# A change to a kernel

A Trainium2 kernel in raw Bass. Each change is traced through the code before it is run; then its result is given, and at the end why.

## The inputs

From the reference program:

~~~python
D_MODEL = 1024
BATCH = 1
SEQ = 512
DEPTH = 1
DEC_BATCH = 1
DEC_SEQ = 64
PAST_LEN = 256
CHUNK = 64
QBLOCK = 128
HEAD_DIM = 64
H_SPARSE = D_MODEL // 256
H_STICK = (3 * D_MODEL) // 512
H_DIFF = (3 * D_MODEL) // 512
DIFF_QK = HEAD_DIM // 2
W_SPARSE = H_SPARSE * HEAD_DIM
W_STICK = H_STICK * HEAD_DIM
W_DIFF = H_DIFF * HEAD_DIM
MIX_WIDTH = W_SPARSE + W_STICK + W_DIFF
N_IDX_HEADS = 8
IDX_DIM = 64
TOPK_MAX = 256
N_EXPERTS = 64
TOP_K = 8
D_EXPERT = D_MODEL // 8
EXPERT_GROUP = 8
ROUTED_SCALE = 2.5
RMS_EPS = 1e-6
PROJ_SIZES = (W_SPARSE, W_SPARSE, W_SPARSE, N_IDX_HEADS * IDX_DIM, IDX_DIM, N_IDX_HEADS,
              W_STICK, W_STICK, W_STICK, W_DIFF, W_DIFF, W_DIFF)
PROJ_SPLITS = tuple(sum(PROJ_SIZES[:i + 1]) for i in range(len(PROJ_SIZES) - 1))
D_PROJ = sum(PROJ_SIZES)
kernel_name = 'hybrid_streaming_encoder_dsa_stick_diff_moe_step'
_drawn_inputs = setup_inputs
def setup_inputs(seed: int = 0) -> dict:
    key = jax.random.key(seed)
    ks = jax.random.split(key, 23)
    def nrm(k, shape, scale=1.0):
        return jax.random.normal(k, shape, jnp.float32) * scale
    d, f, e = D_MODEL, D_EXPERT, N_EXPERTS
    return {
        'x_prompt': nrm(ks[0], (BATCH, SEQ, d)),
        'x_sample': nrm(ks[1], (DEC_BATCH, DEC_SEQ, d)),
        'cache_sparse_kv': nrm(ks[2], (DEPTH, DEC_BATCH, PAST_LEN, 2, H_SPARSE, HEAD_DIM)),
        'cache_sparse_kidx': nrm(ks[3], (DEPTH, DEC_BATCH, PAST_LEN, IDX_DIM)),
        'cache_stick_kv': nrm(ks[4], (DEPTH, DEC_BATCH, PAST_LEN, 2, H_STICK, HEAD_DIM)),
        'cache_diff_kv': nrm(ks[5], (DEPTH, DEC_BATCH, PAST_LEN, 2, H_DIFF, HEAD_DIM)),
        'c_prompt': nrm(ks[6], (BATCH, d)),
        'c_sample': nrm(ks[7], (DEC_BATCH, d)),
        'w_ada': nrm(ks[8], (DEPTH, d, 6 * d), 0.5 * d ** -0.5),
        'b_ada': nrm(ks[9], (DEPTH, 6 * d), 0.02),
        'w_in': nrm(ks[10], (DEPTH, d, D_PROJ), d ** -0.5),
        'w_out': nrm(ks[11], (DEPTH, MIX_WIDTH, d), MIX_WIDTH ** -0.5),
        'lam_diff': nrm(ks[12], (DEPTH, 4, DIFF_QK), 0.1),
        'subln_diff': 1.0 + nrm(ks[13], (DEPTH, HEAD_DIM), 0.02),
        'w_router': nrm(ks[14], (DEPTH, d, e), d ** -0.5),
        'b_router': nrm(ks[15], (DEPTH, e), 0.01),
        'w_e_gate': nrm(ks[16], (DEPTH, e, d, f), d ** -0.5),
        'w_e_up': nrm(ks[17], (DEPTH, e, d, f), d ** -0.5),
        'w_e_down': nrm(ks[18], (DEPTH, e, f, d), f ** -0.5),
        'w_s_gate': nrm(ks[19], (DEPTH, d, f), d ** -0.5),
        'w_s_up': nrm(ks[20], (DEPTH, d, f), d ** -0.5),
        'w_s_down': nrm(ks[21], (DEPTH, f, d), f ** -0.5),
        'g_final': 1.0 + nrm(ks[22], (d,), 0.02),
    }
def setup_inputs(seed=0):
    import zlib
    import numpy as np
    out = dict(_drawn_inputs(seed))
    spreads = {}
    factors = {'cache_stick_kv': 2.892, 'subln_diff': 5.39, 'g_final': 2.827}
    for name, (base, spread) in spreads.items():
        noise = np.random.default_rng([zlib.crc32(name.encode()), seed]).standard_normal(out[name].shape)
        drawn = base * np.exp(spread * noise) if base else spread * noise
        out[name] = __import__('jax').numpy.asarray(drawn.astype(out[name].dtype))
    for name, factor in factors.items():
        out[name] = (out[name] * factor).astype(out[name].dtype)
    return out
~~~

## The kernel

This version passes the check below. Parts that the changes do not touch are left out, as marked.

~~~python
from contextlib import ExitStack
import concourse.bass as bass
from concourse import mybir
F32 = mybir.dt.float32
F32R = mybir.dt.float32r
ALU = mybir.AluOpType
ACT = mybir.ActivationFunctionType
P = 128
D = 1024
KD = D // P
N_PROMPT, N_SAMPLE, PAST = 512, 64, 256
NT = N_PROMPT + N_SAMPLE
HALF = NT // 2
# ... lines 14 to 16 left out
H_A, H_B, H_C = 4, 6, 6
# ... lines 18 to 39 left out
TILES = ([("ki", 0), ("wi", 0)] + [("qi", i) for i in range(4)]
         + [(n, i) for n in ("qa", "ka", "va") for i in range(2)]
         + [(n, i) for n in ("qb", "kb", "vb", "qc", "kc", "vc") for i in range(3)])
N_IN = len(TILES)
SLOT = {"ki": 0, "qi": 1, "qa": 6, "ka": 8, "qb": 10, "kb": 13, "qc": 0, "kc": 3}
ROWS = ("ki", "wi", "ka", "va", "kb", "vb", "kc", "vc")
# ... lines 46 to 50 left out
def make_schedule():
    tile = {n: i for i, n in enumerate(TILES)}
    s = []
    ada = iter(range(4, 12))
    def project(names):
        for k in names:
# ... lines 57 to 62 stand in the diff
    for t in (1, 2, 3, 4):
        for h in range(N_IDX):
            s.append(("score", t, h))
        s.append(("topk", t))
# ... lines 67 to 83 stand in the diff
            if i >= 2:
                s.append(("pv",) + units[i - 2])
            if fill and i % 2 == 1:
                project([fill.pop(0)])
        for k in fill:
            project([k])
    softmax_units([("a", h, t) for t in (1, 2, 3, 4, 0) for h in range(H_A)], TILES[21:27])
    s += [("cache", "c", 0), ("cache", "c", 1)]
    units = [("b", h, j) for h in range(H_B) for j in (3, 2, 1, 0)] \
        + [("s", par, j) for par in (0, 1) for j in (2, 1, 0)]
    v_tiles = list(TILES[27:])
    for i in range(len(units) + 2):
        if i % 2 and v_tiles:
            project([v_tiles.pop(0)])
        if i < len(units):
            s.append(("z",) + units[i])
        if 1 <= i <= len(units):
            s.append(("sp",) + units[i - 1])
# ... lines 102 to 109 stand in the diff
SCHEDULE = make_schedule()
STEP_AT = {step: i for i, step in enumerate(SCHEDULE)}
class Ring:
# ... lines 113 to 122 left out
    def bank(self, key):
        return self.at[key][0]
    def wait_free(self, eng, key):
        b, before, _ = self.at[key]
        if before:
            eng.wait_ge(self.free[b], before)
    def wait_full(self, eng, key, fill=1):
        b, _, fills = self.at[key]
        eng.wait_ge(self.full[b], fills + fill)
    def wait_taken(self, eng, key):
        b, before, _ = self.at[key]
        eng.wait_ge(self.free[b], before + 1)
# ... lines 135 to 138 left out
def build(nc, io):
    ctx = ExitStack()
    with ctx:
        def sb(name, shape, dt=F32, stack=ctx):
            return stack.enter_context(nc.sbuf_tensor(name, shape, dt))
        def sem(name):
            return ctx.enter_context(nc.semaphore(name))
        bank = [ctx.enter_context(nc.psum_tensor(f"bank{i}", [P, 512], F32)) for i in range(8)]
        x_spill = nc.dram_tensor("x_spill", (P, KD, NT), F32).ap()
        gate_rows = nc.dram_tensor("gate_rows", (N_EXPERTS, NT), F32).ap()
        resid = sb("resid", [P, KD, NT])
        h_hi = sb("h_hi", [P, KD, NT], F32R)
# ... lines 151 to 163 stand in the diff
        feat2 = ea("feat2", [P, 8, NT])
        o_t = ea("o_t", [P, KD, NT])
        v_t = ea("v_t", [P, 2, NT])
        pro = ExitStack()
        x_rows = sb("x_rows", [P, 2, D], F32, pro)
        sq = sb("sq", [P, 2, NT], F32, pro)
        hf = sb("hf", [P, 2, NT], F32, pro)
# ... lines 171 to 178 left out
        w_stage = ea("w_stage", [P, 4, KD, P])
        w_hi = ea("w_hi", [P, 2, KD, P], F32R)
        w_lo = ea("w_lo", [P, 2, KD, P], F32R)
# ... lines 182 to 231 left out
        consts = sem("consts")
        vec_in, lam_in, router_in = sem("vec_in"), sem("lam_in"), sem("router_in")
        vec_turned, vec_ready, silu_ready = sem("vec_turned"), sem("vec_ready"), sem("silu_ready")
        lam_dots, lam_exps = sem("lam_dots"), sem("lam_exps")
        x_in = [sem(f"x_in{i}") for i in range(2)]
        xt_full, xt_taken, spilled, resid_in = sem("xt_full"), sem("xt_taken"), sem("spilled"), sem("resid_in")
        sq_ready, sq_used, std_ready, rstd_ready = sem("sq_ready"), sem("sq_used"), sem("std_ready"), sem("rstd_ready")
        norm_ready, c_normed = sem("norm_ready"), sem("c_normed")
# ... lines 240 to 246 stand in the diff
        tr_full = [sem(f"tr_full{i}") for i in range(2)]
        tr_free = [sem(f"tr_free{i}") for i in range(2)]
        o_full, o_free = sem("o_full"), sem("o_free")
        cache_in, v_cache_in = sem("cache_in"), sem("v_cache_in")
        k_rows_out = [sem(f"k_rows_out{i}") for i in range(2)]
        rows_out = sem("rows_out")
        score_ready, picked = sem("score_ready"), sem("picked")
        bias_ready, exp_ready, p_ready = sem("bias_ready"), sem("exp_ready"), sem("p_ready")
        l_ready, capped, sp_ready, run_ready = sem("l_ready"), sem("capped"), sem("sp_ready"), sem("run_ready")
        av_done = sem("av_done")
        dve_step, act_step = sem("dve_step"), sem("act_step")
        r_full, r_taken, gates_ready, gates_turned, gates_copied, gates_out = (
            sem("r_full"), sem("r_taken"), sem("gates_ready"), sem("gates_turned"), sem("gates_copied"), sem("gates_out"))
        gu_in = [sem(f"gu_in{i}") for i in range(2)]
        d_in = sem("d_in")
        g_in = [sem(f"g_in{i}") for i in range(GROUP)]
        gu_hi_ready, gu_lo_ready, d_hi_ready, d_lo_ready = (
            sem("gu_hi_ready"), sem("gu_lo_ready"), sem("d_hi_ready"), sem("d_lo_ready"))
        au_full, sg_ready, gated, hid_ready = sem("au_full"), sem("sg_ready"), sem("gated"), sem("hid_ready")
        hid_hi_ready, hid_lo_ready, down_full, y_added = (
            sem("hid_hi_ready"), sem("hid_lo_ready"), sem("down_full"), sem("y_added"))
        fin_ready, y_full, y_taken = sem("fin_ready"), sem("y_full"), sem("y_taken")
        y_out = [sem(f"y_out{i}") for i in range(2)]
        qk = Ring(3, qk_full, qk_free)
        tr = Ring(2, tr_full, tr_free)
# ... lines 272 to 274 left out
        for step in SCHEDULE:
# ... lines 276 to 286 left out
            elif kind in ("pt", "cache"):
                tr.use(step)
            elif kind == "ada":
                tr.use(step, fills=0)
            if kind == "pv" or (kind == "av" and step[3] == 0):
                o_uses[step] = n_o
                n_o += 1
        score_bank, tr_bank, o_bank = bank[2:5], bank[5:7], bank[7]
        proj_no = {step[1]: i for i, step in enumerate(x for x in SCHEDULE if x[0] == "proj")}
        assert all(proj_no[i] == i for i in range(N_IN))
        N_SPLIT = N_IN + KD
        stage_order = [("ada", n) for n in range(16)]
        for step in SCHEDULE:
            if step[0] == "ada":
                stage_order += [("ada", 4 * step[1] + i) for i in range(4)]
            if step[0] == "proj":
                stage_order.append(("w", step[1]))
        stage_order += [("w", N_IN + i) for i in range(KD)]
        stage_no = {item: i for i, item in enumerate(stage_order)}
        stage_value, _v = {}, [0] * 4
# ... lines 307 to 325 stand in the diff
        unit_no = {st[1:]: i for st, i in index_of(("qk",)).items()}
        stick_no = {st[1:]: i for st, i in index_of(("z",)).items()}
# ... lines 328 to 351 left out
        last_a_qk = last_step(lambda x: x[0] == "qk" and x[1] == "a")
        def cache_blocks(g, part):
            nf = {"i": 1, "a": 2, "b": 3, "c": 3}[g]
            return [(f, t) for f in range(nf) for t in range(2)][4 * part:4 * part + 4]
        def stick_rows(key):
            return N_SAMPLE if key[0] == "s" and key[2] == 2 else P
        def stick_width(key):
# ... lines 359 to 368 stand in the diff
            g = nc.gpsimd
            n = 0 if first else 2
# ... lines 371 to 398 left out
        def _(sp):
            w_ada = io["w_ada"][0].rearrange("(k p) e -> p k e", p=P)
            w_in = io["w_in"][0].rearrange("(k p) e -> p k e", p=P)
# ... lines 402 to 408 stand in the diff
                if kind == "ada":
                    sp.dma_start(dst, w_ada[:, :, P * n:P * n + P]).then_inc(s, 16)
                elif n >= N_IN:
                    e = n - N_IN
                    sp.dma_start(dst, w_out[:, :, P * e:P * e + P]).then_inc(s, 16)
                elif n == 0:
                    c = COL["ki"]
                    for j in range(2):
                        sp.dma_start(dst[:, :, HD * j:HD * j + HD], w_in[:, :, c:c + HD]).then_inc(s, 16)
                else:
                    name, j = TILES[n]
                    c = COL[name] + P * j
                    sp.dma_start(dst, w_in[:, :, c:c + P]).then_inc(s, 16)
# ... lines 422 to 424 left out
            sp.wait_ge(resid_ready, 2 * KD)
            sp.dma_start(r_stage, io["w_router"][0].rearrange("(k p) n -> p k n", p=P)).then_inc(router_in, 16)
            sp.dma_start(b_rows[:, :], io["b_router"].broadcast_to([P, N_EXPERTS])).then_inc(router_in, 16)
            for m, name in enumerate(("w_s_gate", "w_s_up")):
                sp.dma_start(gu_stage[:, 0, m], io[name][0].rearrange("(k p) f -> p k f", p=P)).then_inc(gu_in[0], 16)
            def load_gate_up(g, e):
                if isinstance(g, int) and g == 0 and e == 0:
                    pass
                else:
                    sp.wait_ge(gu_lo_ready, g * GROUP + e)
# ... lines 435 to 437 left out
            def load_down(g):
                sp.wait_ge(d_lo_ready, g * KD + KD)
                sp.dma_start(d_stage[:, :, :], down[g]).then_inc(d_in, 16)
            load_gate_up(0, 0)
            sp.wait_ge(r_taken, 2)
            sp.dma_start(d_stage[:, 0, :], io["w_s_down"][0]).then_inc(d_in, 16)
# ... lines 444 to 462 left out
        def _(pool):
# ... lines 464 to 484 left out
            def load_cache(g):
# ... lines 486 to 491 left out
                before = {"a": ("cache", "i", 0), "b": ("cache", "a", 0), "c": ("cache", "b", 1)}[g]
                tr.wait_full(pool, before)
# ... lines 494 to 503 left out
            def store_rows(step):
# ... lines 505 to 508 left out
                for half in range(2):
                    tr.wait_taken(pool, step + (half,))
# ... lines 511 to 516 left out
                    src_p, src_s = v[:, 0:4, P * j:P * j + w], v[0:N_SAMPLE, 6, P * j:P * j + w]
                    s = rows_out
                pool.dma_start(out_p[name].rearrange("(t p) c -> p t c", p=P)[:, :, P * j:P * j + w], src_p)\
# ... lines 520 to 530 stand in the diff
                    load_cache("a")
                if step == ("cache", "a", 0):
                    load_cache("b")
                if step == ("cache", "c", 0):
                    load_cache("c")
                if step[0] == "max" and step[1] == "c" and step[3] == 0:
                    h = step[2]
                    if h >= 2:
                        for t in range(5):
                            qk.wait_taken(pool, ("c", h - 2, t, 1))
                    elif h == 0:
                        for u in range(H_A):
                            qk.wait_taken(pool, ("a", u, 0, 0))
                    nc.gpsimd.tensor_scalar(bias[:, h % 2, :], dist[:, :], -SLOPE_C[h] / SCALE_C, None, ALU.mult)\
                        .then_inc(bias_ready, 1)
            for m in range(2):
                qk.wait_full(pool, ("c", H_C - 1, 4, m))
# ... lines 548 to 561 left out
        def _(act):
            n_step = 0
            def chain(ins):
                nonlocal n_step
                n_step += 1
                ins.then_inc(act_step, 1)
                act.wait_ge(act_step, n_step)
            def squares(r, src):
# ... lines 570 to 572 left out
                        act.wait_ge(sq_used, m - 1)
                    nc.scalar.activation(sq[:, k % 2, :], src(k), ACT.Square).then_inc(sq_ready, 1)
                act.wait_ge(sq_used, KD * (r + 1))
# ... lines 576 to 586 stand in the diff
                    act.wait_ge(norm_ready, normed + k + 1)
                    for b, (a, z) in enumerate(((0, N_PROMPT), (N_PROMPT, NT))):
                        nc.scalar.activation(w[:, a:z], w[:, a:z], ACT.Identity, scale=mod[:, c + KD + k, b:b + 1],
                                             bias=mod[:, c + k, b:b + 1]).then_inc(hf_ready, 1)
                    act.wait_ge(hf_ready, affine + 2 * k + 2)
                    nc.scalar.copy(h_hi[:, k, :], w).then_inc(h_hi_ready, 1)
# ... lines 593 to 606 stand in the diff
                name, j = TILES[n]
                for b in range(2):
                    act.wait_ge(proj_full, 2 * n + b + 1)
                    if name in ("wi", "va", "vb", "vc"):
                        m = row_sources.index(n)
                        dst = v_t[:, m % 2, :]
                        if b == 0 and m >= 2:
                            for half in range(2):
                                tr.wait_full(act, ("rows", row_sources[m - 2], half))
                    else:
                        dst = feat(SLOT[name] + j)
                        if b == 0 and name in ("qc", "kc"):
                            qk.wait_full(act, last_score)
                    nc.scalar.activation(dst[:, HALF * b:HALF * b + HALF], bank[b][:, 0:HALF], ACT.Copy,
                                         scale=SCALE_A if name == "qb" else 1.0).then_inc(proj_taken, 1)
            def evacuate_rows(step):
# ... lines 623 to 641 left out
                tr.wait_full(act, key[0])
                nc.scalar.activation(dst[0], src[0][:, 0:4 * w].rearrange("p (t c) -> p t c", t=4), ACT.Copy,
                                     scale=scale).then_inc(tr_free[tr.bank(key[0])], 1)
                tr.wait_full(act, key[1])
                nc.scalar.activation(dst[1], src[1][0:N_SAMPLE, 0:w], ACT.Copy, scale=scale)\
# ... lines 647 to 656 stand in the diff
                elif kind == "cache":
                    g, part = key
                    tr.wait_full(act, step)
                    blocks = cache_blocks(g, part)
                    f0 = blocks[0][0]
                    nf = len(blocks) // 2
                    if part == 0 and g == "b":
                        qk.wait_full(act, last_score)
                    if part == 0 and g == "c":
                        qk.wait_full(act, last_a_qk[1:] + (0,))
                    nc.scalar.copy(cache_t[:, cache_slot(g), f0:f0 + nf, :],
                                   tr_bank[tr.bank(step)][:, 0:256 * nf].rearrange("p (f c) -> p f c", f=nf))\
                        .then_inc(tr_free[tr.bank(step)], 1)
                elif kind == "score":
# ... lines 671 to 673 left out
                    qk.wait_full(act, step)
# ... lines 675 to 678 left out
                elif kind == "max":
                    g, h, t = key
                    rows, n, u = tokens(t)[1], keys(t), unit_no[key]
                    for m in range(2 if g == "c" else 1):
                        qk.wait_taken(act, key + (m,))
# ... lines 684 to 686 left out
                elif kind == "pt":
                    g, h, t = key
                    rows, n, u = tokens(t)[1], keys(t), unit_no[key]
                    tr.wait_full(act, step)
# ... lines 691 to 702 left out
                    ins.then_inc(tr_free[tr.bank(step)], 1)
                elif kind == "z":
# ... lines 705 to 707 left out
                    chain(nc.scalar.activation(l, l, ACT.Exp))
                    nc.scalar.activation(l, l, ACT.Ln, bias=1.0).then_inc(l_ready, 1)
                elif kind == "acc":
                    rows, w, u = stick_rows(key), stick_width(key), stick_no[key]
                    qk.wait_full(act, key, 2)
                    if u >= 2:
# ... lines 714 to 719 stand in the diff
                nc.scalar.activation(sq[:, i % 2, :], o_t[:, MIX["c"] + i, :], ACT.Square).then_inc(sq_ready, 1)
                act.wait_ge(sq_used, KD + i + 1)
                act.wait_ge(rstd_ready, 1 + i)
                for b in range(2):
                    nc.scalar.activation(std[:, HALF * b:HALF * b + HALF], score_bank[b][:, 0:HALF], ACT.Sqrt,
                                         scale=1.0 / HD, bias=eps_col[:, 0:1]).then_inc(std_ready, 1)
            for k in range(KD):
                if k == 0:
                    act.wait_ge(proj_full, 2 * N_IN)
                if k >= MIX["c"]:
# ... lines 730 to 736 stand in the diff
                if k >= 2:
                    act.wait_ge(sq_used, m - 1)
                nc.scalar.activation(sg[:, k % 2, :], resid[:, k, :], ACT.Square).then_inc(sq_ready, 1)
            act.wait_ge(sq_used, 2 * KD + 3)
            for b in range(2):
                nc.scalar.activation(std[:, HALF * b:HALF * b + HALF], bank[b][:, 0:HALF], ACT.Sqrt,
                                     scale=1.0 / D, bias=eps_col[:, 0:1]).then_inc(std_ready, 1)
            act.wait_ge(router_in, 32)
            nc.scalar.copy(r_hi[:, :, :], r_stage).then_inc(r_taken, 1)
            def gu_high(s, loads):
                act.wait_ge(gu_in[s], loads)
                nc.scalar.copy(gu_hi[:, s], gu_stage[:, s]).then_inc(gu_hi_ready, 1)
            def down_high(n_d, d, q, n_e):
# ... lines 750 to 753 left out
                nc.scalar.copy(d_hi[:, d % 2, 0:n_e, :], d_stage[:, 0:n_e, P * d:P * d + P]).then_inc(d_hi_ready, 1)
# ... lines 755 to 808 left out
            for t in range(5):
# ... lines 810 to 812 left out
                for c in range(2):
                    m = 2 * t + c
                    act.wait_ge(y_full, m + 1)
                    nc.scalar.copy(y_acc_rows(t)[0:n, 512 * c:512 * c + 512], bank[2 + m % 4][0:n, :]).then_inc(y_taken, 1)
        @block.tensor
        def _(pe):
            mm = nc.tensor.matmul
            def three(out, hi_w, lo_w, hi_x, lo_x, first, last):
                mm(out, hi_w, hi_x, start=first, stop=False)
                mm(out, hi_w, lo_x, start=False, stop=False)
                return mm(out, lo_w, hi_x, start=False, stop=last)
            def halves(b):
                return slice(HALF * b, HALF * b + HALF)
            def mean_square(r, src, stat, width=KD):
                for k in range(width):
                    m = sq_base[r] + k
                    pe.wait_ge(sq_ready, m + 1)
                    for b in range(2):
                        ins = mm(bank[b][:, 0:HALF], stat, src[:, k % 2, halves(b)], start=(k == 0), stop=(k == width - 1))
                    ins.then_inc(sq_used, 1)
            def modulation(n):
# ... lines 834 to 849 stand in the diff
                            pe.wait_ge(proj_taken, 2 * (n - 1) + b + 1)
                    else:
                        pe.wait_ge(resid_ready, 2 * (n - 1 - N_IN) + b + 1)
                    for k in range(KD):
                        if b == 0 and n == 0:
# ... lines 855 to 861 stand in the diff
            pe.wait_ge(vec_in, 6 * 16)
            nc.tensor.transpose(bank[7][:, 0:73], vec_rows[0:73, :], ident[0:73, 0:73]).then_inc(vec_turned, 1)
            for t in range(5):
# ... lines 865 to 871 stand in the diff
                    m = 2 * t + c
                    if m >= 3:
                        pe.wait_ge(xt_taken, m - 2)
                    for i in range(4):
                        k = 4 * c + i
# ... lines 877 to 882 stand in the diff
            pe.wait_ge(std_ready, 2)
            def turn_rows(step):
# ... lines 885 to 889 left out
                tr.wait_free(pe, step + (0,))
# ... lines 891 to 894 left out
                tr.wait_free(pe, step + (1,))
# ... lines 896 to 899 left out
            def wait_cached(g):
                for part in range(2 if g in "bc" else 1):
                    tr.wait_taken(pe, ("cache", g, part))
            def wait_rows(name):
                for st in rows_steps:
                    if TILES[st[1]][0] == name:
                        for half in range(2):
                            tr.wait_taken(pe, st + (half,))
            def key_products(out, q, k_new, k_old, t, key_ready):
                c0, rows = tokens(t)
                if t < 4:
                    return mm(out[:, 0:keys(t)], q[:, c0:c0 + rows], k_new[:, 0:keys(t)], start=True, stop=True)
                mm(out[0:rows, 0:PAST], q[:, c0:c0 + rows], k_old, start=True, stop=True)
                return mm(out[0:rows, PAST:N_KEYS_S], q[:, c0:c0 + rows], k_new[:, N_PROMPT:NT], start=True, stop=True)
            for step in SCHEDULE:
                kind, key = step[0], step[1:]
                if kind == "proj":
# ... lines 917 to 922 stand in the diff
                    g, part = key
                    pe.wait_ge(cache_in, cache_value[g])
                    tr.wait_free(pe, step)
                    b = tr.bank(step)
                    for i, (f, t) in enumerate(cache_blocks(g, part)):
                        ins = nc.tensor.transpose(tr_bank[b][:, P * i:P * i + P], cache_rows[:, t, P * f:P * f + P], ident[:, :])
                    ins.then_inc(tr_full[b], 1)
                elif kind == "score":
# ... lines 931 to 935 left out
                    qk.wait_free(pe, step)
# ... lines 937 to 939 left out
                elif kind == "qk":
# ... lines 941 to 944 left out
                    if (g, h, t) == ("c", 0, 0):
                        wait_cached("c")
                        pe.wait_ge(proj_taken, 2 * N_IN)
                    w = HD if g == "a" else QK_C
                    for m in range(1 if g == "a" else 2):
# ... lines 950 to 952 left out
                        qk.wait_free(pe, k)
# ... lines 954 to 956 left out
                elif kind == "pt":
# ... lines 958 to 960 left out
                    tr.wait_free(pe, step)
# ... lines 962 to 1008 left out
                elif kind == "acc":
# ... lines 1010 to 1014 left out
                    add = dict(start=False, skip_group_check=True)
# ... lines 1016 to 1105 left out
            for t in range(5):
# ... lines 1107 to 1110 left out
                nc.tensor.transpose(bank[4 + t % 2][0:N_EXPERTS, 0:P], r_rows[:, t, 2, :], ident[:, :]).then_inc(gates_turned, 1)
# ... lines 1112 to 1136 left out
        def _(dve):
            v = nc.vector
            n_step = 0
            def chain(ins):
                nonlocal n_step
# ... lines 1142 to 1157 stand in the diff
                    if k < KD:
                        if k >= 2:
                            dve.wait_ge(h_lo_ready, inc + k - 1)
                        v.tensor_tensor(dst[:, k % 2, :], src[:, k, :], rstd[:, :], ALU.mult).then_inc(norm_ready, 1)
                    if k:
                        low(dst[:, (k - 1) % 2, :], k - 1, inc)
            def low(src, k, base):
                dve.wait_ge(h_hi_ready, base + k + 1)
                v.tensor_tensor(h_lo[:, k, :], src, h_hi[:, k, :].bitcast(F32), ALU.subtract).then_inc(h_lo_ready, 1)
            def invert_std(value):
                dve.wait_ge(std_ready, value)
# ... lines 1169 to 1183 stand in the diff
                    dve.wait_ge(xt_full, m + 1)
                    v.tensor_copy(o_t[:, 4 * c:4 * c + 4, c0:c0 + n],
                                  bank[2 + m % 3][:, 0:4 * n].rearrange("p (k t) -> p k t", k=4)).then_inc(xt_taken, 1)
            dve.wait_ge(consts, N_CONSTS)
            chain(v.scalar_tensor_tensor(out=dist[:, :], in0=dist[:, :], scalar=-1.0, in1=dist[:, :], op0=ALU.mult,
                                         op1=ALU.max))
            chain(v.memset(dist[0:CHUNK, 512 - CHUNK:512], -NEG))
            dve.wait_ge(lam_in, 16)
            for i in range(2):
                a = lam_rows[:, 2 * QK_C * i:2 * QK_C * i + QK_C]
                b = lam_rows[:, 2 * QK_C * i + QK_C:2 * QK_C * (i + 1)]
                v.tensor_tensor_reduce(out=a, in0=a, in1=b, scale=1.0, scalar=0.0, op0=ALU.mult, op1=ALU.add,
                                       accum_out=lam_dot[:, i:i + 1]).then_inc(lam_dots, 1)
# ... lines 1197 to 1209 stand in the diff
                    n, m, rows = keys(t), score_no[step], tokens(t)[1]
                    if m == 0:
                        for half in range(2):
                            tr.wait_taken(dve, ("rows", 1, half))
                    qk.wait_taken(dve, step)
# ... lines 1215 to 1232 left out
                elif kind == "max":
# ... lines 1234 to 1236 left out
                    if g == "a":
# ... lines 1238 to 1240 left out
                        if u >= 2:
                            qk.wait_taken(dve, unit_key[u - 2] + (0,))
# ... lines 1243 to 1296 left out
                elif kind == "sp":
# ... lines 1298 to 1305 left out
                    sp = sp_buf[0:rows, u % 3, :]
# ... lines 1307 to 1316 left out
                    if g == "b" and j in (1, 2):
# ... lines 1318 to 1322 left out
                        v.tensor_tensor(run[:, j - 1, P:w], sp[:, P:w], later, ALU.add).then_inc(run_ready, 1)
# ... lines 1324 to 1334 left out
            for i in range(3):
# ... lines 1336 to 1339 left out
                v.tensor_scalar(o, o, vec[:, 72:73], 1.0 - LAM_INIT, ALU.mult, ALU.mult).then_inc(c_normed, 1)
            for k in range(KD):
                low(o_t[:, k, :], k, KD)
            dve.wait_ge(resid_in, 16)
            for n in range(4, 12):
                tr.wait_taken(dve, ("ada", n))
# ... lines 1346 to 1352 stand in the diff
                    for a, z, stream in parts:
                        r = resid[:, e, a:z]
                        ins = v.scalar_tensor_tensor(out=r, in0=bank[b][:, a - HALF * b:z - HALF * b],
                                                     scalar=mod[:, 2 * KD + e, stream:stream + 1], in1=r,
                                                     op0=ALU.mult, op1=ALU.add)
# ... lines 1358 to 1360 left out
            v.tensor_tensor(r_lo[:, :, :], r_stage, r_hi[:, :, :].bitcast(F32), ALU.subtract).then_inc(r_taken, 1)
# ... lines 1362 to 1365 left out
            def down_low(n_d, d, n_e):
                dve.wait_ge(d_hi_ready, n_d + 1)
                v.tensor_tensor(d_lo[:, d % 2, 0:n_e, :], d_stage[:, 0:n_e, P * d:P * d + P],
                                d_hi[:, d % 2, 0:n_e, :].bitcast(F32), ALU.subtract).then_inc(d_lo_ready, 1)
# ... lines 1370 to 1392 left out
            def add_y(q, d, first):
                for b in range(2):
                    i = 2 * d + b
                    dve.wait_ge(down_full, q * 2 * KD + (i + 1))
                    y, part = y_acc[:, d, HALF * b:HALF * b + HALF], bank[4 + i % 4][:, 0:HALF]
# ... lines 1398 to 1495 left out
~~~

## The check

Each version is built for the chip and then run in the instruction-level simulator with its race detector on. The run must end, and the outputs must be finite and agree with the reference within bounds. A version can fail by a data race, a semaphore race, a deadlock, NaN or inf, wrong values, a read of memory that it has not written, or a refusal by the build. The simulator fills memory that was never written with NaN and refuses most reads of bytes that still belong to an earlier tile. The race detector takes semaphore waits and drains, with what follows from them, as order. Queue order serves between TensorE's matmuls and transposes, except in the row-tile case below; on another engine it does not order a compute instruction's write after an earlier compute instruction's read, whatever the distance. It also counts as data races, when nothing orders them, two engines on one PSUM bank and 32-partition quadrant, reads included; two matmuls from different row tiles of one tiling mode into one bank and quadrant; and two Pool instructions in which different Q7 cores both read or both write the same 16 partitions, the cores being counted from each operand's start partition. A wait on an engine's compute instruction covers its earlier compute instructions. Most reads of SBUF or PSUM bytes last written under another tensor's name are refused, padding included.

## Change 1, to the kernel above

~~~diff
--- before.py
+++ after.py
@@ -57,6 +57,11 @@
             s.append(("proj", tile[k]))
             if k[0] in ROWS:
                 s.append(("rows", tile[k]))
+    def project_with_ada(k):
+        n = next(ada, None)
+        s.extend([("ada", n), ("proj", tile[k]), ("turn", n)] if n is not None else [("proj", tile[k])])
+        if k[0] in ROWS:
+            s.append(("rows", tile[k]))
     project(TILES[:6])
     s.append(("cache", "i", 0))
     tiles = list(TILES[6:21])
@@ -67,17 +72,21 @@
         for _ in range(3 if t < 4 else 2):
             project([tiles.pop(0)])
     for k in tiles:
-        project([k])
-        s.append(("ada", next(ada)))
+        project_with_ada(k)
     s.append(("cache", "a", 0))
     s += [("cache", "b", 0), ("cache", "b", 1)]
     def softmax_units(units, fill=()):
         fill = list(fill)
         n = len(units)
         for i in range(n + 2):
+            m = next(ada, None) if i % 4 == 0 and units[0][0] == "a" else None
+            if m is not None:
+                s.append(("ada", m))
             if i < n:
                 s.append(("qk",) + units[i])
                 s.append(("max",) + units[i])
+            if m is not None:
+                s.append(("turn", m))
             if 1 <= i <= n:
                 s.append(("norm",) + units[i - 1])
                 s.append(("pt",) + units[i - 1])
@@ -102,8 +111,6 @@
             s.append(("acc",) + units[i - 1])
         if i >= 2:
             s.append(("av",) + units[i - 2])
-        if i % 6 == 5:
-            s += [("ada", n) for n in [next(ada, None)] if n is not None]
     assert next(ada, None) is None
     softmax_units([("c", h, t) for h in range(H_C) for t in range(5)])
     return s
@@ -151,13 +158,13 @@
         h_lo = sb("h_lo", [P, KD, NT], F32R)
         ident = sb("ident", [P, P])
         ones = sb("ones", [P, P])
-        vec_rows = sb("vec_rows", [73, P])
         vec = sb("vec", [P, 73])
         silu_c = sb("silu_c", [P, KD, 2])
-        c_split = sb("c_split", [P, KD, 4], F32R)
         mod = sb("mod", [P, 6 * KD, 2])
         std = sb("std", [P, NT])
         rstd = sb("rstd", [P, NT])
+        vec_rows = rstd[0:73, 0:P]
+        mod_rows = std[0:2, 0:512]
         eps_col = sb("eps_col", [P, 1])
         early = ExitStack()
         ea = lambda name, shape, dt=F32: sb(name, shape, dt, early)
@@ -240,7 +247,7 @@
         hf_ready, h_hi_ready, h_lo_ready = sem("hf_ready"), sem("h_hi_ready"), sem("h_lo_ready")
         w_in_s = [sem(f"w_in{i}") for i in range(4)]
         w_hi_ready, w_lo_ready = sem("w_hi_ready"), sem("w_lo_ready")
-        ada_full = sem("ada_full")
+        ada_rows, rows_copied, ada_full = sem("ada_rows"), sem("rows_copied"), sem("ada_full")
         proj_full, proj_taken, resid_ready = sem("proj_full"), sem("proj_taken"), sem("resid_ready")
         qk_full = [sem(f"qk_full{i}") for i in range(3)]
         qk_free = [sem(f"qk_free{i}") for i in range(3)]
@@ -307,19 +314,10 @@
         for i, item in enumerate(stage_order):
             _v[i % 4] += 32 if item == ("w", 0) else 16
             stage_value[item] = _v[i % 4]
-        def wait_stage(eng, i):
-            eng.wait_ge(w_in_s[i % 4], stage_value[stage_order[i]])
-        def wait_multiplied(eng, i):
-            kind, n = stage_order[i]
-            if kind == "w":
-                eng.wait_ge(proj_full, 2 * n + 2)
-            else:
-                eng.wait_ge(ada_full, n + 1)
-        N_ADA_FIRST = 16
-        def items_of(step):
-            if step[0] == "proj":
-                return [stage_no[("w", step[1])]]
-            return [stage_no[("ada", 4 * step[1] + i)] for i in range(4)]
+        def wait_stage(eng, item):
+            eng.wait_ge(w_in_s[stage_no[item] % 4], stage_value[item])
+        def staged(item):
+            return w_stage[:, stage_no[item] % 4]
         def index_of(kinds):
             return {st: i for i, st in enumerate(x for x in SCHEDULE if x[0] in kinds)}
         score_no = index_of(("score",))
@@ -359,10 +357,12 @@
             return H_B // 2 * N_SAMPLE if key[0] == "s" else N_PROMPT - P * key[2]
         row_sources = [st[1] for st in rows_steps if TILES[st[1]][0][0] in "vw"]
         sq_base = [0, KD + 3, 2 * KD + 3]
-        def split_low(eng, e, i):
-            eng.wait_ge(w_hi_ready, i + 1)
-            e.tensor_tensor(w_lo[:, i % 2], w_stage[:, i % 4], w_hi[:, i % 2].bitcast(F32), ALU.subtract)\
+        def split_low(eng, e, n):
+            eng.wait_ge(w_hi_ready, n + 1)
+            e.tensor_tensor(w_lo[:, n % 2], staged(("w", n)), w_hi[:, n % 2].bitcast(F32), ALU.subtract)\
                 .then_inc(w_lo_ready, 1)
+        def vector_splits(step):
+            return STEP_AT[("topk", 4)] < STEP_AT[step] < STEP_AT[("qk", "a", 0, 1)]
         def y_acc_rows(t):
             return gu_stage[:, t % 2, 0].rearrange("p k f -> p (k f)")
         def constants(pool, first):
@@ -402,7 +402,8 @@
             w_out = io["w_out"][0].rearrange("(k p) e -> p k e", p=P)
             for i, item in enumerate(stage_order):
                 if i >= 4:
-                    sp.wait_ge(w_lo_ready, i - 3)
+                    before, n_before = stage_order[i - 4]
+                    sp.wait_ge(w_lo_ready if before == "w" else ada_rows, n_before + 1)
                 dst = w_stage[:, i % 4]
                 s = w_in_s[i % 4]
                 kind, n = item
@@ -520,11 +521,10 @@
                     .then_inc(s, 16)
                 pool.dma_start(out_s[name][:, P * j:P * j + w], src_s).then_inc(s, 16)
             load_cache("i")
-            pool.wait_ge(w_lo_ready, N_ADA_FIRST + 1)
             for step in SCHEDULE:
-                if step[0] in ("proj", "ada"):
-                    for i in items_of(step):
-                        split_low(pool, nc.gpsimd, i + 1)
+                if step[0] == "proj" and not vector_splits(step):
+                    pool.wait_ge(w_lo_ready, step[1] + 1)
+                    split_low(pool, nc.gpsimd, step[1] + 1)
                 if step[0] == "rows":
                     store_rows(step)
                 if step == ("score", 1, 0):
@@ -576,11 +576,11 @@
                 for b in range(2):
                     nc.scalar.activation(std[:, HALF * b:HALF * b + HALF], bank[b][:, 0:HALF], ACT.Sqrt,
                                          scale=1.0 / D, bias=eps_col[:, 0:1]).then_inc(std_ready, 1)
-            def split_high(i):
-                wait_stage(act, i)
-                if i >= 2:
-                    wait_multiplied(act, i - 2)
-                nc.scalar.copy(w_hi[:, i % 2], w_stage[:, i % 4]).then_inc(w_hi_ready, 1)
+            def split_high(n):
+                wait_stage(act, ("w", n))
+                if n >= 2:
+                    act.wait_ge(proj_full, 2 * (n - 1))
+                nc.scalar.copy(w_hi[:, n % 2], staged(("w", n))).then_inc(w_hi_ready, 1)
             def modulated(dst, c, normed, affine):
                 for k in range(KD):
                     w = dst[:, k % 2, :]
@@ -593,14 +593,12 @@
             act.wait_ge(vec_ready, 1)
             nc.scalar.activation(silu_c[:, :, :].rearrange("p k b -> p b k"),
                                  vec[:, 56:72].rearrange("p (b k) -> p b k", b=2), ACT.Silu).then_inc(silu_ready, 1)
-            act.wait_ge(silu_ready, 1)
-            nc.scalar.copy(c_split[:, :, 0:2], silu_c[:, :, :]).then_inc(silu_ready, 1)
-            for i in range(N_ADA_FIRST + 1):
-                split_high(i)
             act.wait_ge(xt_taken, 10)
+            act.wait_ge(ada_full, 4)
             act.wait_ge(consts, N_CONSTS)
             squares(0, lambda k: o_t[:, k, :])
             modulated(hf, 0, 0, 0)
+            split_high(0)
             act.wait_ge(lam_dots, 2)
             nc.scalar.activation(lam_exp[:, :], lam_dot[:, :], ACT.Exp).then_inc(lam_exps, 1)
             def evacuate_projection(n):
@@ -647,10 +645,8 @@
                     .then_inc(tr_free[tr.bank(key[1])], 1)
             for step in SCHEDULE:
                 kind, key = step[0], step[1:]
-                if kind in ("proj", "ada"):
-                    for i in items_of(step):
-                        split_high(i + 1)
                 if kind == "proj":
+                    split_high(step[1] + 1)
                     evacuate_projection(step[1])
                 elif kind == "rows":
                     evacuate_rows(step)
@@ -714,6 +710,7 @@
                         act.wait_ge(av_done, u - 1)
                     b = qk.bank(key)
                     qk.take(nc.scalar.activation(a_t[0:rows, u % 2, 0:w], score_bank[b][0:rows, 0:w], ACT.Exp), key)
+            act.wait_ge(ada_full, 12)
             for i in range(3):
                 act.wait_ge(o_free, n_o)
                 act.wait_ge(rows_out, 32 * 8)
@@ -730,7 +727,7 @@
                     act.wait_ge(c_normed, k - MIX["c"] + 1)
                 nc.scalar.copy(h_hi[:, k, :], o_t[:, k, :]).then_inc(h_hi_ready, 1)
             for n in range(N_IN + 1, N_SPLIT):
-                split_high(stage_no[("w", n)])
+                split_high(n)
             act.wait_ge(resid_ready, 2 * KD)
             for k in range(KD):
                 m = KD + 3 + k
@@ -834,16 +831,20 @@
                 step = ("ada", n)
                 tr.wait_free(pe, step)
                 for i in range(4):
-                    s, c = stage_no[("ada", 4 * n + i)], 4 * i
-                    pe.wait_ge(w_lo_ready, s + 1)
-                    out = tr_bank[tr.bank(step)][:, c:c + 4]
+                    item = ("ada", 4 * n + i)
+                    wait_stage(pe, item)
                     for k in range(KD):
-                        mm(out, w_hi[:, s % 2, k, :], c_split[:, k, :], start=(k == 0), stop=False)
-                        ins = mm(out, w_lo[:, s % 2, k, :], c_split[:, k, :], start=False, stop=(k == KD - 1))
-                    ins.then_inc(ada_full, 1)
+                        ins = mm(tr_bank[tr.bank(step)][0:2, P * i:P * i + P], silu_c[:, k, :], staged(item)[:, k, :],
+                                 start=(k == 0), stop=(k == KD - 1))
+                    ins.then_inc(ada_rows, 1)
+            def turn_modulation(n):
+                pe.wait_ge(rows_copied, n + 1)
+                for j in range(4):
+                    ins = nc.tensor.transpose(tr_bank[tr.bank(("ada", n))][:, 2 * j:2 * j + 2],
+                                              mod_rows[:, P * j:P * j + P], ident[0:2, 0:2])
+                ins.then_inc(ada_full, 1)
             def project(n):
-                s = stage_no[("w", n)]
-                pe.wait_ge(w_lo_ready, s + 1)
+                pe.wait_ge(w_lo_ready, n + 1)
                 for b in range(2):
                     if n < N_IN + 1:
                         if n:
@@ -855,7 +856,7 @@
                             pe.wait_ge(h_lo_ready, k + 1)
                         if b == 0 and n == N_IN:
                             pe.wait_ge(h_lo_ready, KD + k + 1)
-                        ins = three(bank[b][:, 0:HALF], w_hi[:, s % 2, k, :], w_lo[:, s % 2, k, :],
+                        ins = three(bank[b][:, 0:HALF], w_hi[:, n % 2, k, :], w_lo[:, n % 2, k, :],
                                     h_hi[:, k, halves(b)], h_lo[:, k, halves(b)], k == 0, k == KD - 1)
                     ins.then_inc(proj_full, 1)
             pe.wait_ge(consts, 2)
@@ -865,7 +866,7 @@
                 c0, n = tokens(t)
                 if t:
                     if t == 1:
-                        pe.wait_ge(silu_ready, 3)
+                        pe.wait_ge(silu_ready, 1)
                     modulation(t - 1)
                 pe.wait_ge(x_in[t % 2], 16 * (t // 2 + 1))
                 for c in range(2):
@@ -877,6 +878,8 @@
                         ins = nc.tensor.transpose(bank[2 + m % 3][:, n * i:n * i + n], x_rows[0:n, t % 2, P * k:P * k + P],
                                                   ident[0:n, 0:n])
                     ins.then_inc(xt_full, 1)
+                if t:
+                    turn_modulation(t - 1)
             pe.wait_ge(xt_taken, 10)
             pe.wait_ge(consts, N_CONSTS)
             mean_square(0, sq, ones[:, :])
@@ -917,6 +920,8 @@
                     project(step[1])
                 elif kind == "ada":
                     modulation(step[1])
+                elif kind == "turn":
+                    turn_modulation(step[1])
                 elif kind == "rows":
                     turn_rows(step)
                 elif kind == "cache":
@@ -1142,16 +1147,19 @@
                 n_step += 1
                 ins.then_inc(dve_step, 1)
                 dve.wait_ge(dve_step, n_step)
+            def copy_modulation(n):
+                dve.wait_ge(ada_rows, 4 * n + 4)
+                if n:
+                    dve.wait_ge(ada_full, n)
+                v.tensor_copy(mod_rows[:, :], tr_bank[tr.bank(("ada", n))][0:2, :]).then_inc(rows_copied, 1)
             def modulation(n):
                 step = ("ada", n)
-                dve.wait_ge(ada_full, 4 * n + 4)
-                part = tr_bank[tr.bank(step)][:, 0:16].rearrange("p (e b) -> p e b", b=4)
+                dve.wait_ge(ada_full, n + 1)
+                part = tr_bank[tr.bank(step)][:, 0:8].rearrange("p (e b) -> p e b", b=2)
                 add1 = 1.0 if n in (2, 3, 8, 9) else 0.0
                 for b in range(2):
-                    m = mod[:, 4 * n:4 * n + 4, b]
-                    chain(v.scalar_tensor_tensor(out=m, in0=part[:, :, b], scalar=add1, in1=vec[:, 4 * n:4 * n + 4],
-                                                 op0=ALU.add, op1=ALU.add))
-                    ins = v.tensor_tensor(m, part[:, :, 2 + b], m, ALU.add)
+                    ins = v.scalar_tensor_tensor(out=mod[:, 4 * n:4 * n + 4, b], in0=part[:, :, b], scalar=add1,
+                                                 in1=vec[:, 4 * n:4 * n + 4], op0=ALU.add, op1=ALU.add)
                 tr.take(ins, step)
             def normed(src, dst, inc):
                 for k in range(KD + 1):
@@ -1169,15 +1177,10 @@
                 v.reciprocal(rstd[:, :], std[:, :]).then_inc(rstd_ready, 1)
             dve.wait_ge(vec_turned, 1)
             v.tensor_copy(vec[:, :], bank[7][:, 0:73]).then_inc(vec_ready, 1)
-            dve.wait_ge(silu_ready, 2)
-            v.tensor_tensor(c_split[:, :, 2:4], silu_c[:, :, :], c_split[:, :, 0:2].bitcast(F32), ALU.subtract)\
-                .then_inc(silu_ready, 1)
-            split_low(dve, v, 0)
             for t in range(5):
                 c0, n = tokens(t)
                 if t:
-                    for i in range(4):
-                        split_low(dve, v, 4 * t - 3 + i)
+                    copy_modulation(t - 1)
                     modulation(t - 1)
                 for c in range(2):
                     m = 2 * t + c
@@ -1197,13 +1200,19 @@
             invert_std(2)
             dve.wait_ge(rstd_ready, 1)
             normed(o_t, hf, 0)
+            split_low(dve, v, 0)
             dve.wait_ge(lam_exps, 1)
             chain(v.memset(lam_fac[:, 0:1], 1.0))
             chain(v.tensor_tensor(lam_fac[:, 1:2], lam_exp[:, 0:1], lam_exp[:, 1:2], ALU.subtract))
             chain(v.tensor_scalar(lam_fac[:, 1:2], lam_fac[:, 1:2], LAM_INIT, None, ALU.add))
             for step in SCHEDULE:
                 kind, key = step[0], step[1:]
+                if kind == "proj" and vector_splits(step):
+                    dve.wait_ge(w_lo_ready, step[1] + 1)
+                    split_low(dve, v, step[1] + 1)
                 if kind == "ada":
+                    copy_modulation(step[1])
+                elif kind == "turn":
                     modulation(step[1])
                 elif kind == "score":
                     t, h = key
@@ -1346,7 +1355,7 @@
             for e in range(KD):
                 n = N_IN + e
                 if e < KD - 1:
-                    split_low(dve, v, stage_no[("w", n + 1)])
+                    split_low(dve, v, n + 1)
                 for b in range(2):
                     dve.wait_ge(proj_full, 2 * n + b + 1)
                     parts = [(0, HALF, 0)] if b == 0 else [(HALF, N_PROMPT, 0), (N_PROMPT, NT, 1)]
~~~

### Trace

1. Hunks in order.
- Schedule: `project_with_ada` emits ada, proj, turn, rows; ada 8..11 move into the "a" softmax units; the stick-loop ada goes.
- Buffers: `vec_rows` becomes `rstd[0:73, 0:P]`, `mod_rows` is `std[0:2, 0:512]`, `c_split` goes.
- Semaphores: `ada_rows`, `rows_copied` added; `ada_full` now counts turns.
- `wait_stage` and `staged` take an item; `wait_multiplied` and `items_of` go.
- `split_low` is indexed by weight number n; `vector_splits` added.
- SP: slot reuse waits on `w_lo_ready` or `ada_rows`.
- Pool: splits only at proj steps outside `vector_splits`.
- ACT: `split_high(n)`; prologue splits and the `c_split` copy go; waits `ada_full` 4 and 12; `split_high(step[1] + 1)` at each proj.
- PE: `modulation` multiplies `silu_c` by `w_stage` into `tr_bank[..][0:2, :]`; `turn_modulation` added; `project` uses `n % 2`; `silu_ready` wait is 1.
- DVE: `copy_modulation`, shorter `modulation`, `split_low(dve, v, 0)` moved, splits under `vector_splits`, tail `split_low(dve, v, n + 1)`.

2. Schedule by hand. TILES: 0 ki, 1 wi, 2-5 qi, 6-7 qa, 8-9 ka, 10-11 va, 12-14 qb, 15-17 kb, 18-20 vb. The t loop pops 3+3+3+2 = 11 tiles, 6..16, leaving 17..20. After ("topk", 4): proj 15, rows 15, proj 16, rows 16, ada 4, proj 17, turn 4, rows 17, ada 5, proj 18, turn 5, rows 18, ada 6, and so on to ada 7. Ada 8..11 fall at i = 0, 4, 8, 12 of the "a" units, so `assert next(ada, None) is None` holds. ("qk", "a", 0, 1) is the first unit, so the `STEP_AT` key exists.

3. Operands. The new matmul has stationary `silu_c[:, k, :]` [128, 2] and moving `staged(item)[:, k, :]` [128, 128], both F32 in SBUF, output [2, 128] in PSUM. Four outputs fill 512 fp32 columns, one bank. The groups run one after another, each with `start=(k == 0)`, so none is cleared while open. The transpose takes [2, 128] with `ident[0:2, 0:2]` into [128, 2]. The DVE `scalar_tensor_tensor` has one PSUM tensor input. SBUF use shrinks. No printed operand breaks a rule.

4. Aliases. Does `vec_rows` collide with `rstd`? Its load is left out. PE's transpose increments `vec_turned`; DVE waits `vec_turned` 1 before its `reciprocal` into `rstd`. The name is `rstd` throughout. Does `mod_rows` collide with `std`? The first Sqrt follows `act.wait_ge(ada_full, 4)`, which covers turn 3 and, through `rows_copied` 4, the last copy. The copy for ada 4 follows `dve.wait_ge(rstd_ready, 1)`, which covers the reciprocal's read of `std`. Later Sqrts follow `ada_full` 12. Copy n follows `dve.wait_ge(ada_full, n)`, the previous turn's read. Each pair is ordered.

5. Prologue. At t = 1 PE runs modulation(0) (`ada_rows` to 4), x transposes m = 2, 3, then turn 0. m = 3 needs `xt_taken` 1; DVE has given 2 at t = 0. DVE copies, waits `ada_full` 1, modulates, then drains x. At t = 4, m = 9 needs `xt_taken` 7, and DVE has given 8 by the end of t = 3. On the tr bank, the matmuls, the copy (`ada_rows` 4n+4), the transposes (`rows_copied` n+1) and the read (`ada_full` n+1) alternate under waits; reuse is under `tr.wait_free`. SP item i = 4 waits `ada_rows` 1; i = 16 (w0) waits `ada_rows` 13, reached at t = 4. The prologue ends.

6. Splits. `split_high(n)` waits `proj_full` 2(n-1), the end of projection n-2, the last reader of slot n % 2; `split_low` inherits this through `w_hi_ready` n+1. Low 0 is on DVE, 1..15 on Pool, 16..21 on DVE (proj 15..20), then Pool again. Each split at a proj step is preceded by `wait_ge(w_lo_ready, step[1] + 1)`, so increments from the two engines stay in sequence there. The removed `pool.wait_ge(w_lo_ready, N_ADA_FIRST + 1)` is replaced by that wait with value 1.

7. Staging through w16. Stage numbers: ada items 0..15, then w0 = 16 up to w16 = 32. Each w load waits on the low split four items back: w16 waits `w_lo_ready` 13, long met. ACT at proj 15 splits w16, DVE gives `w_lo_ready` 17, ACT evacuates 15 (`proj_taken` 32), and PE runs project(16).

8. Staging at ada 4. Since ada 4 precedes proj 17, the order is ada items 16..19 at stages 33..36 and w17 at stage 37, slot 1. For i = 37, `stage_order[33]` is ("ada", 16), so SP executes `sp.wait_ge(ada_rows, 17)`. That increment comes from the first group of PE's modulation(4). Can PE reach it before ACT needs w17?

9. ACT at proj 16 runs `split_high(step[1] + 1)` first, so `wait_stage(act, ("w", 17))` blocks on `w_in_s[1]`. `evacuate_projection(16)` and `evacuate_rows(("rows", 16))` stand behind it in ACT's program. Before the change ACT looked one stage item ahead (`split_high(i + 1)`), and consumed ada items itself; now it looks five items ahead across an ada step.

10. PE's order is project(16), turn_rows(("rows", 16)), modulation(4). Tile 16 is ("kb", 1), and "kb" is in ROWS. `turn_rows` claims two ring keys, `step + (0,)` and `step + (1,)`, in a ring of two banks, so ada 4 takes a bank just used by rows 16. `modulation` opens with `tr.wait_free(pe, step)`, a wait on `free[b]`. The free for a rows key is incremented by ACT in `evacuate_rows`: `.then_inc(tr_free[tr.bank(key[0])], 1)`. The body of `Ring.use` and the data wait in `turn_rows` are left out; the printed `wait_taken` at `before + 1` shows that the following user of the bank waits for this increment.

11. The cycle: ACT waits for the w17 load; SP waits `ada_rows` 17; PE's modulation(4) waits `tr_free` from evacuate_rows(16); that instruction is behind ACT's blocked wait. DVE is meanwhile held at proj 16 in `split_low(17)` on `w_hi_ready` 18 and increments none of these. No other engine raises `ada_rows` or fills stage 37. The waits cannot be met on any timing. The same shape recurs at proj 17, 18 and 19.

12. Remaining places. In the "a" units no tr use lies between ada m and turn m. The tail `split_high(n)` for n = 31..37 and `split_low(dve, v, n + 1)` agree in numbering with `project`'s `w_lo_ready` n+1. These lie after the stall of step 11.

13. Weighing. Steps 3 to 7 found the new accesses before proj 16 legal and ordered, so no race or refusal is expected earlier. The cycle of step 11 is certain on every schedule and is met first. The forecast is that the run stops at proj 16 / ada 4 with ACT, SP, PE and DVE waiting on each other.

Verdict before the run: it deadlocks (chance of passing: 3 in 100).

### Result

The version deadlocked.

~~~text
DeadlockException: Deadlock detected!
simulate(): machine quiescent with 6 timeline(s) still parked — deadlock:
  Core 0: ACT waits for SP, SP waits for PE, PE waits for ACT.
  The program has branches, so an instruction said to be still to come may never run.
  Core 0: ACT is stuck at I-918 (EventSemaphore, just before kernel.py:583): w_in1 (Sem125) is 144 and must be >= 160. SP I-124 (DMACopy, kernel.py:422) would add 16, but SP is stuck at it; 12 more instructions would add to it.
  Core 0: SP is stuck at I-124 (DMACopy, kernel.py:422): ada_rows (Sem130) is 16 and must be >= 17. PE I-3353 (Matmult, kernel.py:837) would add 1, but comes 14 instructions after I-3337, where PE is stuck; 31 more instructions would add to it.
  Core 0: PE is stuck at I-3337 (EventSemaphore, just before kernel.py:896): proj_taken (Sem134) is 32 and must be >= 34. ACT I-921 (Activation, kernel.py:618) would add 1, but comes 2 instructions after I-918, where ACT is stuck; 27 more instructions would add to it.
  Core 0: DVE is stuck at I-7401 (TensorTensor, kernel.py:362): w_hi_ready (Sem128) is 17 and must be >= 18. ACT I-919 (TensorCopy, kernel.py:583) would add 1, but comes 1 instruction after I-918, where ACT is stuck; 20 more instructions would add to it.
  Core 0: PL is stuck at I-444 (EventSemaphore, just before kernel.py:520): tr_free1 (Sem145) is 9 and must be >= 10. ACT I-926 (Activation, kernel.py:641) would add 1, but comes 5 instructions after I-918, where ACT is stuck; 42 more instructions would add to it.
~~~

## Trying a fix

Step 11 found it: `w_in1` 144 of 160 is w17's load, `ada_rows` 16 of 17 is SP's slot wait. PE parks earlier than predicted, at `proj_taken` 34 inside `turn_rows`. A repair must stage each ada quartet behind the next weight, everywhere.

~~~diff
--- before.py
+++ after.py
@@ -303,10 +303,11 @@
         assert all(proj_no[i] == i for i in range(N_IN))
         N_SPLIT = N_IN + KD
-        stage_order = [("ada", n) for n in range(16)]
+        stage_order, ada_behind = [("ada", n) for n in range(16)], []
         for step in SCHEDULE:
             if step[0] == "ada":
-                stage_order += [("ada", 4 * step[1] + i) for i in range(4)]
+                ada_behind += [("ada", 4 * step[1] + i) for i in range(4)]
             if step[0] == "proj":
-                stage_order.append(("w", step[1]))
+                stage_order += [("w", step[1])] + ada_behind
+                ada_behind = []
         stage_order += [("w", N_IN + i) for i in range(KD)]
         stage_no = {item: i for i, item in enumerate(stage_order)}
~~~

w17 moves to stage 33, behind w13's split; ada 16 to 19 take stages 34 to 37 and wait at most for w17's split at proj 16. w18 waits for ada 16, multiplied before project(17). Ada 5 to 11 follow the same rule, and w27 releases ada 11. `stage_value` follows the new order. The remaining risk is a fault after proj 16 that the stall hid, such as one in the scheduled turns. Chance of passing: 85 in 100.

The patched version passed the check.

The run confirms the forecast that w17, at stage 33, no longer waits behind ada 16 to 19, and no fault hidden after proj 16 showed; the patched version was not run on a chip. The patch cures the fault. Under it ada 19 waits for w17's split, not w16's. "must stage" is too strong: splitting w17 on ACT after `evacuate_rows` would also break the cycle of step 11, though that move would not serve every later weight: w21, staged behind ada 32 to 35, would need its split later still, after the cache copies (neither was run).

## Why change 1 failed

A load into a `w_stage` slot waits for the consumer of the item four places back, so a load must not stand four or more places behind an item that can be consumed only after that load has been used. The passing kernel had the same `append` line; there ACT's `split_high(i + 1)` followed stage numbers and SP waited only on `w_lo_ready`. The waits are real semaphores in program order, so a chip would hang too; the Trainium skill, Debugging Trainium Hangs, names unsatisfiable waits as a hang cause (not run).

The trace in hindsight. Steps 8 and 9 decided it. Step 11 is false in "PE's modulation(4) waits `tr_free` from evacuate_rows(16)": PE stops earlier, in `turn_rows` for tile 16, before `modulation(4)`; the same blocked ACT holds it. Step 11's "recurs at proj 17, 18 and 19" holds but stops short: ada 8 precedes proj 21, so w21 queues behind its items too, and tile 20 has a rows step ahead of ada 8. The patched version queues ada 8 to 11 behind the next weight as well. Step 7's "Each w load waits on the low split four items back" is false for w0 to w3, which wait for `ada_rows` 13 to 16; the deadlock does not turn on it. Steps 4 and 10 rested on left-out lines.

To carry over. When a change makes another engine the consumer of some items in a shared ring of staging slots, moves a consuming step in the schedule, or re-indexes a lookahead such as `step[1] + 1`, list the load order against each engine's order of demand, and check that no load needed early waits on a consumer scheduled later.
